# A change to a kernel

A Trainium2 kernel in Tile. Each change is traced through the code before it is run; then its result is given, and at the end why.

## The inputs

From the reference program:

~~~python
D_MODEL = 2048
BATCH = 1
SEQ = 256
DEPTH = 1
N_MEM = 256
D_MIX = D_MODEL
GROUP_W = D_MIX // 4
GLA_HEADS = 4
GLA_DV = GROUP_W // GLA_HEADS
GLA_DK = GLA_DV // 2
GLA_QK = GLA_HEADS * GLA_DK
GLA_V = GLA_HEADS * GLA_DV
GLA_RANK = 16
GLA_GATE_NORM = 16.0
GLA_CHUNK = 64
FNET_GROUPS = 4
FNET_CH = GROUP_W // FNET_GROUPS
HY_W = GROUP_W
HY_ORDER = 2
HY_BANDS = 16
HY_EMB = 2 * HY_BANDS + 1
HY_FFN = 64
HY_DECAY_SLOW = -math.log(1e-2) / 1.5
HY_DECAY_FAST = -math.log(1e-2) / 0.3
SC_W = GROUP_W
SHORT_W = 3
IN_SPLITS = (GLA_QK, GLA_QK, GLA_V, GLA_V, 2 * GLA_RANK, GROUP_W, 3 * HY_W, 3 * SC_W)
D_IN = 2 * GLA_QK + 2 * GLA_V + 2 * GLA_RANK + GROUP_W + 3 * HY_W + 3 * SC_W
XA_HEADS = 4
XA_HD = D_MODEL // XA_HEADS
D_FF = ((8 * D_MODEL // 3 + 255) // 256) * 256
EPS = 1e-6
DEPTH_2 = 2
CHUNK = 64
Q_BLOCK = 128
N_A = DEPTH_2 // 2
N_B = DEPTH_2 - N_A
CONV_E = D_MODEL
CONV_WIDTH = 31
DIFF_HEADS = 8
DIFF_HEAD_DIM = 128
DIFF_V = DIFF_HEADS * 2 * DIFF_HEAD_DIM
def setup_inputs(seed=0):
    out = dict(first_inputs(seed))
    for name, value in second_inputs(seed + 1).items():
        if name != "x":
            out[name + "_2"] = value
    return out
def setup_inputs(seed=0):
    import zlib
    import numpy as np
    out = dict(_drawn_inputs(seed))
    spreads = {}
    factors = {'gla_gk_b': 4.565,
     'gla_norm_g': 8.0,
     'hy_ffn_b1': 8.0,
     'hy_ffn_b2': 7.66,
     'hy_sin_freq': 8.0,
     'grp_norm_g': 3.203,
     'mem_norm_g': 8.0,
     'a_norm_g_2': 4.831,
     'a_dw_b_2': 2.892,
     'a_ln_g_2': 6.014,
     'a_ln_b_2': 6.394,
     'kv_norm_g_2': 5.857,
     'k_norm_g_2': 8.0,
     'b_norm_g_2': 6.071,
     'b_q_norm_g_2': 8.0,
     'b_subln_g_2': 8.0}
    for name, (base, spread) in spreads.items():
        noise = np.random.default_rng([zlib.crc32(name.encode()), seed]).standard_normal(out[name].shape)
        drawn = base * np.exp(spread * noise) if base else spread * noise
        out[name] = __import__('jax').numpy.asarray(drawn.astype(out[name].dtype))
    for name, factor in factors.items():
        out[name] = (out[name] * factor).astype(out[name].dtype)
    return out
~~~

## The kernel

This version passes the check below. Parts that the changes do not touch are left out, as marked.

~~~python
import math
from contextlib import ExitStack
import numpy as np
import concourse.bass as bass
import concourse.tile as tile
from concourse import mybir
from concourse._compat import with_exitstack
F32 = mybir.dt.float32
R32 = mybir.dt.float32r
I32 = mybir.dt.int32
AF = mybir.ActivationFunctionType
ALU = mybir.AluOpType
AX = mybir.AxisListType
P = 128
D = 2048
S = 256
DFF = 5632
EPS = 1e-6
TAPS = 31
NARROW = 2
LAM_INIT = 0.8 - 0.6 * math.exp(-0.3 * (2 - 1))
NEG = -3.0e38
IN_CHUNKS = (("hv", 2080), ("hx1", 2592), ("hx2", 3104), ("qk", 0), ("v", 512), ("g", 1024),
             ("f", 1568), ("sc", 4128), ("sh", 4640), ("sb", 3616))
LR0 = 1536
VEC = (("n0", 16), ("n1", 16), ("n2", 16), ("mem", 16), ("fin", 16), ("an", 16), ("kvn", 16), ("bn", 16),
       ("dwb", 16), ("lng", 16), ("lnb", 16), ("glag", 1), ("grp", 12), ("hyw", 36), ("scw", 12),
       ("kng", 1), ("qng", 1), ("subg", 2), ("hb1", 1), ("hb2", 1), ("hfr", 1), ("dww", TAPS * 16))
VOFF = {}
_o = 0
for _n, _c in VEC:
    VOFF[_n] = _o
    _o += _c
NVEC = _o
@with_exitstack
def two_block_kernel(ctx: ExitStack, tc: tile.TileContext, io: dict, dbg=None, stop=None):
    nc = tc.nc
    PS = bass.MemoryType.PSUM
    cpool = ctx.enter_context(tc.tile_pool(name="cpool", bufs=1))
    gpool = ctx.enter_context(tc.tile_pool(name="gpool", bufs=30))
    wpool = ctx.enter_context(tc.tile_pool(name="wpool", bufs=6))
    spool = ctx.enter_context(tc.tile_pool(name="spool", bufs=2))
    accp = ctx.enter_context(tc.tile_pool(name="accp", bufs=4, space=PS))
    auxp = ctx.enter_context(tc.tile_pool(name="auxp", bufs=4, space=PS))
    count = [0]
    def g(shape, dt=F32, name="g"):
        count[0] += 1
        return gpool.tile([P] + shape, dt, tag="g", name=f"{name}_{count[0]}")
    def small(shape, name, bufs=6):
        count[0] += 1
        return spool.tile([P] + shape, F32, tag=name, name=f"{name}_{count[0]}", bufs=bufs)
    def const(shape, name, dt=F32):
        return cpool.tile(shape, dt, tag=name, name=name)
    def act(out, in_, func=AF.Copy, **kw):
        nc.scalar.activation(out=out, in_=in_, func=func, **kw)
    def tt(out, a, b, op, eng=None):
        (eng or nc.vector).tensor_tensor(out=out, in0=a, in1=b, op=op)
    def stt(out, a, s, b, op0, op1):
        nc.vector.scalar_tensor_tensor(out=out, in0=a, scalar=s, in1=b, op0=op0, op1=op1)
    def ts(out, a, s1, op0, s2=None, op1=None):
        if op1 is None:
            nc.vector.tensor_scalar(out=out, in0=a, scalar1=s1, scalar2=None, op0=op0)
        else:
            nc.vector.tensor_scalar(out=out, in0=a, scalar1=s1, scalar2=s2, op0=op0, op1=op1)
    def mm(out, lhsT, rhs, start=True, stop=True):
        nc.tensor.matmul(out, lhsT=lhsT, rhs=rhs, start=start, stop=stop)
    def mm3(out, a, b, start=True, stop=True):
        mm(out, a[0], b[0], start, False)
        mm(out, a[0], b[1], False, False)
        mm(out, a[1], b[0], False, stop)
    def at_(pair, *idx):
        return tuple(x[idx] for x in pair)
    def tr(out, in_, n=P):
        nc.tensor.transpose(out, in_, ident[:n, :n])
    def rsqrt(out, t, name, pause=1):
        u = small(list(t.shape[1:]), "ru" + name)
        if pause:
            yield pause
        act(u, t, AF.Sqrt)
        if pause:
            yield pause
        nc.vector.reciprocal(out=out, in_=u)
        stt(u, out, -0.5, out, ALU.mult, ALU.mult)
        tt(u, u, t, ALU.mult)
        stt(out, u, 1.5, out, ALU.add, ALU.mult)
    def rstd(out, ss, n, name, pause=1):
        t = small(list(ss.shape[1:]), "rt" + name)
        ts(t, ss, 1.0 / n, ALU.mult, EPS, ALU.add)
        yield from rsqrt(out, t, name, pause)
    def sumsq(out, x):
        j = small([512], "junk", 1)
        act(j[:, : x.shape[-1]], x, AF.Square, accum_out=out)
    ident = const([P, P], "ident")
    vec = const([P, NVEC], "vec")
    negt = const([P, 2], "negt")
    ind = const([P, 2], "ind")
    hyw1 = const([33, 64], "hyw1")
    hyw2 = const([64, 64], "hyw2")
    ones = const([P, 1], "ones")
    neglam = const([P, 1], "neglam")
    ga = const([P, 16], "ga")
    r = {k: const([P, 2], "r_" + k) for k in ("x", "mem", "q", "qk", "f", "b")}
    r34 = const([P, 2, 2], "r_34")
    r["h3"], r["h34"] = r34[:, 0, :], r34[:, 1, :]
    def V(name, i=0, n=P):
        o = VOFF[name] + i
        return vec[:n, o : o + 1]
    tasks = []
    banks = [4]
    done = set()
    def spawn(gen, beside=False):
        tasks.append([gen, 0, beside])
    def take(n):
        while banks[0] < n:
            yield
        banks[0] -= n
        count[0] += 1
        return [auxp.tile([P, 512], F32, tag="aux", name=f"aux{count[0]}_{i}") for i in range(n)]
    def give(n):
        banks[0] += n
    def until(*names):
        while not all(n in done for n in names):
            yield
    def step():
        turns = 2 if "mixers" not in done else 3
        for t in list(tasks):
            if t[1] > 0:
                t[1] -= 1
                continue
            if t[2] and not turns:
                continue
            try:
                w = next(t[0])
                t[1] = (w or 1) - 1
                if w and t[2]:
                    turns -= 1
            except StopIteration:
                tasks.remove(t)
    LH = {}
    def transpose_chunk(ps, x):
        for b in range(2):
            pv = ps[b].rearrange("p (q t) -> p q t", q=2)
            for q in range(2):
                for t in range(2):
                    tr(pv[:, q, t * P : (t + 1) * P], x[:, t, (2 * b + q) * P : (2 * b + q + 1) * P])
    def split_from(name, j, srcs, gains=None):
        hi = g([4, S], R32, "hi")
        lo = g([4, S], R32, "lo")
        if gains is None:
            for b in range(2):
                h = hi[:, 2 * b : 2 * b + 2, :]
                act(h, srcs[b])
                tt(lo[:, 2 * b : 2 * b + 2, :], srcs[b], h.bitcast(F32), ALU.subtract)
        else:
            for k in range(4):
                src = srcs[k // 2][:, k % 2, :]
                act(hi[:, k, :], src, scale=gains[k])
                stt(lo[:, k, :], src, gains[k], hi[:, k, :].bitcast(F32), ALU.mult, ALU.subtract)
        LH[name, j] = (hi, lo)
    def parts_of(src, shape, name, gain=None, n=P):
        pair = g(shape, R32, name + "h"), g(shape, R32, name + "l")
        put_parts(pair, src, gain, n)
        return pair
    def put_parts(pair, src, gain=None, n=P):
        hi, lo = pair[0][:n], pair[1][:n]
        if gain is None:
            act(hi, src)
            tt(lo, src, hi.bitcast(F32), ALU.subtract)
        else:
            act(hi, src, scale=gain)
            stt(lo, src, gain, hi.bitcast(F32), ALU.mult, ALU.subtract)
    def halves(ps):
        return [p.rearrange("p (q t) -> p q t", q=2) for p in ps]
    def to_lhs(x, *targets):
        ps = yield from take(2)
        transpose_chunk(ps, x)
        for name, j, gains in targets:
            split_from(name, j, halves(ps), gains)
        give(2)
    units = []
    def chunk(lhs, w, kunits, done_cb, n=512):
        box = {}
        res = []
        for i, (j, u) in enumerate(kunits):
            res.append(dict(lhs=(lhs, j), w=w, u=u, box=box, first=i == 0, last=i == len(kunits) - 1,
                            cb=done_cb, n=n))
        return res
    def narrow(lhs, w, us, done_cb):
        box = {}
        return [dict(lhs=(lhs, 2 * i), w=w, u=u, box=box, first=i == 0, last=i == 1, cb=done_cb, n=256)
                for i, u in enumerate(us)]
    def pair_order(a, b):
        return a[:-1] + b[:-1] + a[-1:] + b[-1:]
    RAW, AHEAD = 3, 2
    WARM, ROWS0 = 14, 2
    CONV_STEP, LAG1, LAG2 = 13, 2, 2
    split_at = [0]
    dma_at = [0]
    raws = {}
    parts = {}
    def emit_dma(i):
        u = units[i]
        if i == 0:
            t = wpool.tile([P, 4, 512], F32, tag="raw", name="raw0", bufs=RAW)
            for h in range(2):
                nc.sync.dma_start(out=t[:, 2 * h : 2 * h + 2, :], in_=io[u["w"]][u["u"]][:, 2 * h : 2 * h + 2, :])
            raws[i] = t
            return
        if u["w"] == "lr":
            return
        t = wpool.tile([P, 4, 512], F32, tag="raw", name=f"raw{i}", bufs=RAW)
        nc.sync.dma_start(out=t, in_=io[u["w"]][u["u"]])
        raws[i] = t
    def emit_split(h):
        i, hf = divmod(h, 2)
        u = units[i]
        if dma_at[0] <= i:
            emit_dma(i)
            dma_at[0] = i + 1
        if u["w"] == "lr":
            if hf == 0:
                lrw = g([16, 32], name="lrw")
                nc.gpsimd.dma_start(out=lrw, in_=io["lrw"])
                ab = g([16, 2, 32], R32, name="lrs")
                act(ab[:, :, 0, :], lrw)
                tt(ab[:, :, 1, :], lrw, ab[:, :, 0, :].bitcast(F32), ALU.subtract)
                parts[i, 0] = ab
            return
        src = raws[i][:, 2 * hf : 2 * hf + 2, :]
        a = wpool.tile([P, 2, 512], R32, tag="wh", name=f"wh{h}")
        b = wpool.tile([P, 2, 512], R32, tag="wl", name=f"wl{h}")
        act(a, src)
        tt(b, src, a.bitcast(F32), ALU.subtract, u.get("eng"))
        parts[i, hf] = (a, b)
        if hf == 1:
            del raws[i]
    def ahead(h):
        h = min(h, 2 * len(units))
        while split_at[0] < h:
            emit_split(split_at[0])
            split_at[0] += 1
            i = split_at[0] // 2
            while dma_at[0] < min(i + RAW, len(units)):
                emit_dma(dma_at[0])
                dma_at[0] += 1
    def emit_mm(i, hf):
        u = units[i]
        box = u["box"]
        if u["first"] and hf == 0:
            box["ps"] = [accp.tile([P, 512], F32, tag="acc", name=f"acc{i}_{t}") for t in range(2)]
        ps = box["ps"]
        if u["w"] == "lr":
            if hf:
                return
            w = parts.pop((i, 0)).rearrange("p k a n -> p k (a n)")
            for k in range(16):
                for e, x in enumerate(LH["x", k // 4]):
                    mm(ps[0][:64, :S], w[:, k, :], x[:, k % 4, :], k + e == 0, k + e == 16)
            return
        wh, wl = parts.pop((i, hf))
        if u["n"] == 256:
            wh, wl = (w.rearrange("p k (a n) -> p (k a) n", a=2) for w in (wh, wl))
            ks = [(u["lhs"][1] + hf, q, q) for q in range(4)]
        else:
            ks = [(u["lhs"][1], 2 * hf + q, q) for q in range(2)]
        n = u["n"]
        for e, (j, k, q) in enumerate(ks):
            hi, lo = LH[u["lhs"][0], j]
            f = u["first"] and hf == 0 and e == 0
            l = u["last"] and hf == 1 and e == len(ks) - 1
            for t in range(2):
                o = ps[t][:, :n]
                a, b = hi[:, k, t * P : (t + 1) * P], lo[:, k, t * P : (t + 1) * P]
                mm(o, a, wh[:, q, :], f, False)
                mm(o, a, wl[:, q, :], False, False)
                mm(o, b, wh[:, q, :], False, l)
    def late(u):
        yield from until("r x")
        u["cb"](u["box"]["ps"])
    def run():
        for i, u in enumerate(units):
            l, j = u["lhs"]
            keys = [(l, j)] if u["n"] == 512 else [(l, j), (l, j + 1)] if u["n"] == 256 else [(l, k) for k in range(4)]
            n = 0
            while not all(k in LH for k in keys):
                step()
                n += 1
                assert n < 200, (keys, u["w"], i, [t[0].__name__ for t in tasks])
            for hf in range(2):
                emit_mm(i, hf)
                ahead(int(2 * i + hf + 1 + 2 * AHEAD))
            if u["last"]:
                if "r x" in done:
                    u["cb"](u["box"]["ps"])
                else:
                    spawn(late(u))
            step()
        n = 0
        while tasks:
            step()
            n += 1
            if stop is not None and n > 60:
                break
            assert n < 500, [t[0].__name__ for t in tasks]
    def scaled(ps, rr, func=AF.Copy, name="ev", n=512):
        o = g([2, n], name=name)
        for t in range(2):
            act(o[:, t, :], ps[t][:, :n], func, scale=rr[:, t : t + 1])
        return o
    X = {}
    MIX = {}
    def load_chunk(src, c, name):
        o = g([2, 512], name=name)
        nc.gpsimd.dma_start(out=o, in_=io[src].rearrange("(t p) d -> p t d", p=P)[:, :, c * 512 : (c + 1) * 512])
        return o
    class Rows:
        def __init__(self, key, eng):
            self.key, self.eng, self.acc = key, eng, None
        def add(self, raw):
            act(raw, raw, AF.Square)
            if self.acc is None:
                self.acc = raw
            else:
                tt(self.acc, self.acc, raw, ALU.add, self.eng)
        def finish(self):
            acc, key = self.acc, self.key
            for n in (2, 1):
                tt(acc[:, 0:n, :], acc[:, 0:n, :], acc[:, n : 2 * n, :], ALU.add, self.eng)
            yield 1
            (ps,) = yield from take(1)
            for t in range(2):
                mm(ps[:, t : t + 1], acc[:, 0, t * P : (t + 1) * P], ones)
            ss = small([2], "ss" + key, 1)
            nc.vector.tensor_copy(ss, ps[:, 0:2])
            give(1)
            yield from rstd(r[key], ss, D, key, 0 if key == "x" else 1)
            if key == "x":
                ts(r["qk"], r["x"], 0.125, ALU.mult)
                done.add("r x")
    def finish_stats(ss, out, n, key):
        s2 = small([2, 2], "s2" + key, 1)
        tt(s2, ss[:, 0:2, :], ss[:, 2:4, :], ALU.add)
        s1 = small([2], "s1" + key, 1)
        tt(s1, s2[:, 0, :], s2[:, 1, :], ALU.add)
        yield from rstd(out, s1, n, key)
    def load_rows(src, j, q=None):
        raw = g([4, S], name="raw" + src)
        (q or nc.gpsimd).dma_start(out=raw, in_=io[src][:, 4 * j : 4 * j + 4, :])
        return raw
    def operand(raw, name, gains, j):
        rv = raw.rearrange("p (a q) t -> p a q t", a=2)
        split_from(name, j, [rv[:, 0], rv[:, 1]], gains)
    def mem_operands():
        yield from until("in sc")
        rows = Rows("mem", nc.gpsimd)
        raws = [load_rows("memT", j) for j in range(2)]
        yield from until("in sh")
        for j in range(4):
            raw = raws.pop(0)
            operand(raw, "mem", [V("mem", 4 * j + k) for k in range(4)], j)
            rows.add(raw)
            if j < 2:
                raws.append(load_rows("memT", j + 2))
            yield 1
        yield from rows.finish()
    def mix_done(y, grp, gains):
        ss = small([2], "ssg%d" % grp, 1)
        for t in range(2):
            sumsq(ss[:, t : t + 1], y[:, t, :])
        yield 1
        rr = small([2], "rg%d" % grp, 1)
        yield from rstd(rr, ss, 512, "g%d" % grp)
        for t in range(2):
            act(y[:, t, :], y[:, t, :], scale=rr[:, t : t + 1])
        yield 1
        yield from to_lhs(y, ("mix", grp, gains))
    def short_conv(x, wname, wbase):
        ps = yield from take(2)
        transpose_chunk(ps, x)
        hv = halves(ps)
        y = g([4, S], name="scy")
        for k in range(4):
            w = [V(wname, (wbase + k) * 3 + j) for j in range(3)]
            src = hv[k // 2][:, k % 2, :]
            act(y[:, k, :], src, scale=w[1])
            stt(y[:, k, 1:S], src[:, 0 : S - 1], w[0], y[:, k, 1:S], ALU.mult, ALU.add)
            stt(y[:, k, 0 : S - 1], src[:, 1:S], w[2], y[:, k, 0 : S - 1], ALU.mult, ALU.add)
        give(2)
        yield 2
        ps = yield from take(2)
        for t in range(2):
            for k in range(4):
                tr(ps[t][:, k * P : (k + 1) * P], y[:, k, t * P : (t + 1) * P])
        return ps
    def hyena_short(i):
        n = ("hv", "hx1", "hx2")[i]
        yield 1
        ps = yield from short_conv(MIX.pop(n), "hyw", 4 * i)
        o = g([2, 512], name=n + "c")
        for t in range(2):
            act(o[:, t, :], ps[t])
        give(2)
        MIX[n + "c"] = o
        done.add(n + "c")
    def reduce_sin(out, x, n):
        k = g([S], name="sk")
        magic = 12582912.0
        ts(k[:n], x, 1.0 / (2 * math.pi), ALU.mult, magic, ALU.add)
        ts(k[:n], k[:n], magic, ALU.subtract)
        c1 = 6.28125
        c2 = float(np.float32(2 * math.pi - c1).view(np.uint32) & np.uint32(0xFFFFF000))
        c2 = float(np.array([int(c2)], np.uint32).view(np.float32)[0])
        c3 = 2 * math.pi - c1 - c2
        for c in (c1, c2, c3):
            stt(x, k[:n], -c, x, ALU.mult, ALU.add)
        lim = 3.1415925
        ts(x, x, lim, ALU.min, -lim, ALU.max)
        act(out, x, AF.Sin)
    def hyena_filter():
        def loaded(shape, name, src, n=P):
            raw = g(shape, name=name)
            nc.sync.dma_start(out=raw[:n], in_=src)
            yield 2
            return parts_of(raw[:n], shape, name, n=n)
        featT = g([S], name="featT")
        nc.sync.dma_start(out=featT[:33], in_=io["featT"])
        w3 = []
        for o in range(2):
            w3.append((yield from loaded([2, 512], "hyw3", io["hyw3"][:, o], 64)))
        hprev = None
        for layer in range(2):
            (ps,) = yield from take(1)
            if layer == 0:
                mm(ps[:64, :S], hyw1, featT[:33])
            else:
                mm(ps[:64, :S], hyw2, hprev[:64])
            x = g([S], name="sx")
            ts(x[:64], ps[:64, :S], V("hb1" if layer == 0 else "hb2", 0, 64), ALU.add, V("hfr", 0, 64), ALU.mult)
            give(1)
            h = g([S], name="sh")
            reduce_sin(h[:64], x[:64], 64)
            hprev = h
            yield 1
        hp = parts_of(hprev[:64], [S], "shp", n=64)
        fqs = g([2, 512], name="fq")
        fz = yield from loaded([2, 512], "fz", io["fz"])
        MIX["fz"] = fz
        for o in range(2):
            dec = g([2, 512], name="dec")
            nc.sync.dma_start(out=dec, in_=io["decay"][o : o + 1, :].partition_broadcast(P))
            sk = small([512], "skip", 1)
            nc.sync.dma_start(out=sk[0:1], in_=io["skip"][o : o + 1, :])
            yield 2
            act(dec, dec, AF.Abs)
            hh = [g([2, 512], name="hh%d" % d) for d in range(2)]
            for d in range(2):
                ps = yield from take(2)
                for t in range(2):
                    mm3(ps[t], at_(hp, slice(0, 64), slice(t * P, (t + 1) * P)), at_(w3[o], slice(0, 64), d))
                for t in range(2):
                    act(hh[d][:, t, :], dec[:, d, :], AF.Exp, scale=negt[:, t : t + 1])
                    tt(hh[d][:, t, :], ps[t], hh[d][:, t, :], ALU.mult)
                give(2)
                yield 1
            nc.vector.memset(hh[1][0:1, 0, :], 0.0)
            a = g([2, 512], name="fa")
            tt(a, hh[0], hh[1], ALU.add)
            tt(a[0:1, 0, :], a[0:1, 0, :], sk[0:1], ALU.add)
            tt(hh[1], hh[0], hh[1], ALU.subtract)
            ap = parts_of(a, [2, 512], "fa")
            yield 1
            dp = parts_of(hh[1], [2, 512], "fd")
            yield 1
            fre = g([2, 512], name="fre")
            fp = g([2, 512], name="fp")
            fq = fqs[:, o, :]
            def freq(ps, c0, x):
                for k in range(2):
                    mm3(ps, at_(fz, slice(None), k, slice(c0, c0 + P)), at_(x, slice(None), k), k == 0, k == 1)
            for b in range(2):
                ps = yield from take(2)
                freq(ps[0], b * P, ap)
                freq(ps[1], 256 + b * P, dp)
                act(fre[:, b, :], ps[0])
                act(fp[:, b, :], ps[1])
                if b == 0:
                    act(fq, ps[0])
                    nc.vector.memset(fp[0:1, 0, :], 0.0)
                give(2)
                yield 1
            (ps,) = yield from take(1)
            freq(ps, 256, ap)
            act(fq[0:1, :], ps[0:1, :])
            give(1)
            MIX["filt", o] = (fre, fp, fq)
            done.add("filt%d" % o)
            yield 1
            if o == 0:
                MIX["iz"] = yield from loaded([4, S], "iz", io["iz"])
                done.add("iz")
    def long_conv(z, o):
        fre, fp, fq = MIX.pop(("filt", o))
        fz = MIX["fz"]
        zp = parts_of(z, [2, 512], "z")
        yield from until("iz")
        iz = MIX["iz"]
        out = yield from take(2)
        yield 1
        for b in range(2):
            ps = yield from take(2)
            for q in range(2):
                for k in range(2):
                    mm3(ps[q], at_(fz, slice(None), k, slice(q * 256 + b * P, q * 256 + (b + 1) * P)),
                        at_(zp, slice(None), k), k == 0, k == 1)
            yr = g([2, 512], name="yraw")
            tmp = g([2, 512], name="ytmp")
            tt(yr[:, 0, :], ps[0], fre[:, b, :], ALU.mult)
            tt(yr[:, 1, :], ps[0], fp[:, b, :], ALU.mult)
            tt(tmp[:, 0, :], ps[1], fp[:, b, :], ALU.mult)
            tt(tmp[:, 1, :], ps[1], fq if b == 0 else fre[:, b, :], ALU.mult)
            give(2)
            tt(yr[:, 0, :], yr[:, 0, :], tmp[:, 0, :], ALU.subtract)
            tt(yr[:, 1, :], yr[:, 1, :], tmp[:, 1, :], ALU.add)
            yield 1
            yp = parts_of(yr, [2, 512], "yp")
            yield 1
            for t in range(2):
                for q in range(2):
                    mm3(out[t], at_(iz, slice(None), 2 * q + b, slice(t * P, (t + 1) * P)), at_(yp, slice(None), q),
                        b + q == 0, b + q == 2)
        return out
    def hyena():
        yield from until("hvc", "hx1c", "filt0")
        ps = yield from long_conv(MIX.pop("hvc"), 0)
        x1 = MIX.pop("hx1c")
        for t in range(2):
            tt(x1[:, t, :], ps[t], x1[:, t, :], ALU.mult)
        give(2)
        yield from until("hx2c", "filt1")
        ps = yield from long_conv(x1, 1)
        x2 = MIX.pop("hx2c")
        for t in range(2):
            tt(x2[:, t, :], ps[t], x2[:, t, :], ALU.mult)
        give(2)
        MIX.pop("fz")
        MIX.pop("iz")
        done.add("hyena")
        yield from mix_done(x2, 2, [V("grp", 4 + k) for k in range(4)])
    def gla():
        yield from until("gla in", "hyena")
        gl = g([8, P], name="gl")
        nc.sync.dma_start(out=gl, in_=io["gl"])
        gkw = g([2, 512], name="gkw")
        nc.sync.dma_start(out=gkw[:64, 0, :], in_=io["gkw"])
        nc.sync.dma_start(out=gkw[:, 1, :], in_=io["gkb"].partition_broadcast(P))
        yield 2
        glm, gmask = gl[:, 0:6], gl[:, 6:8]
        glr = g([6, P], R32, "glr")
        act(glr, glm)
        indr = small([2], "indr", 1).bitcast(R32)
        act(indr, ind)
        qk, v, sg, lr = (MIX.pop(k) for k in ("qk", "v", "g", "lr"))
        ps = yield from take(2)
        gk = g([2, 512], name="gk")
# ... lines 565 to 595 left out
        def times(kind, src, t):
            ev = e[kind][:, t, :].rearrange("p (h d k) -> p h d k", h=4, d=2)
            tt(ev, ev, src[:, t].unsqueeze(2).to_broadcast([P, 4, 2, 64]), ALU.mult)
        for t in range(2):
            gv = [x[:, t, :].rearrange("p (h d k) -> p h d k", h=4, d=2) for x in gp]
            for m in range(3):
# ... lines 602 to 611 left out
                elif m == 1:
                    act(e["eb"][:, t, :], ps, AF.Exp)
                    times("eb", q4, t)
                else:
                    act(e["el"][:, t, :], ps, AF.Exp)
                    times("el", k4, t)
# ... lines 618 to 620 left out
        def S_(n):
            return st[n // 2][:, n % 2, :]
# ... lines 623 to 723 left out
    def shortconv():
        p = MIX.pop("sp")
        yield 1
        ps = yield from short_conv(p, "scw", 0)
        y = g([2, 512], name="yd")
        for t in range(2):
            act(y[:, t, :], ps[t])
        give(2)
        yield from until("in sb")
        tt(y, y, MIX.pop("sb"), ALU.mult)
        yield 1
        yield from mix_done(y, 3, [V("grp", 8 + k) for k in range(4)])
    def in_done(name):
        def cb(ps):
            rx = r["x"]
            if name == "g":
                MIX[name] = scaled(ps, rx, AF.Silu, name)
                done.add("gla in")
            elif name == "qk":
                o = g([2, 512], name="qk")
# ... lines 744 to 751 left out
            elif name == "sh":
# ... lines 753 to 756 left out
                spawn(shortconv(), True)
            else:
                MIX[name] = scaled(ps, rx, name=name)
            if name in ("hv", "hx1", "hx2"):
                spawn(hyena_short(("hv", "hx1", "hx2").index(name)), True)
            if name == "f":
                spawn(fnet(), True)
            done.add("in " + name)
        return cb
    for c, (name, _) in enumerate(IN_CHUNKS):
        units += chunk("x", "w_in", [(j, 4 * c + j) for j in range(4)], in_done(name))
        if name == "qk":
            units += [dict(lhs=("x", 0), w="lr", u=0, box={}, first=True, last=True, cb=in_done("lr"), n=32)]
    KT, VM = {}, {}
    def key_done(h):
        def task(k):
            yield 1
            ps = yield from take(2)
            transpose_chunk(ps, k)
            o = g([4, S], name="KT")
            for b in range(2):
                act(o[:, 2 * b : 2 * b + 2, :], halves(ps)[b])
            give(2)
            KT[h] = o
        def cb(ps):
            spawn(task(scaled(ps, r["mem"], name="k")))
        return cb
    def val_done(h):
        def cb(ps):
            VM[h] = scaled(ps, r["mem"], name="VM")
        return cb
    for c in range(8):
        units += chunk("mem", "w_xkv", [(j, 4 * c + j) for j in range(4)], key_done(c) if c < 4 else val_done(c - 4))
    SSX = {}
    def residual(key, nxt, j):
        def task():
            yield 1
            for t in range(2):
                sumsq(SSX[key][:, j, t : t + 1], X[j][:, t, :])
            yield from to_lhs(X[j], *nxt(j))
            if j == 3:
                yield from finish_stats(SSX[key], r[key], D, key)
                if key == "q":
                    done.add("mixers")
                    ts(r["qk"], r["q"], 512 ** -0.5, ALU.mult)
        def cb(ps):
            if j == 0:
                SSX[key] = small([4, 2], "ss" + key, 1)
            for t in range(2):
                tt(X[j][:, t, :], X[j][:, t, :], ps[t], ALU.add)
            spawn(task())
        return cb
    def load_x():
        for c in range(4):
            X[c] = load_chunk("x", c, "X")
            yield 1
    def out_first(ps):
        pass
    MIXORD = (2, 1, 3, 0)
# ... lines 816 to 862 left out
    def q_done(h):
        def cb(ps):
            spawn(head(h, scaled(ps, r["qk"], name="q")))
        return cb
# ... lines 867 to 871 left out
    GU = {}
    def gate_done(j):
        def cb(ps):
            GU[j] = scaled(ps, r["f"], AF.Silu, "gate")
        return cb
    def up_done(j):
        def task():
            yield 1
            yield from to_lhs(GU.pop(j), ("act", j, None))
        def cb(ps):
            for t in range(2):
                stt(GU[j][:, t, :], ps[t], r["f"][:, t : t + 1], GU[j][:, t, :], ALU.mult, ALU.mult)
            spawn(task())
        return cb
    def gate_up(j):
        return (chunk("ff", "w_gate_up", [(k, 4 * j + k) for k in range(4)], gate_done(j))
                + chunk("ff", "w_gate_up", [(k, 4 * (11 + j) + k) for k in range(4)], up_done(j)))
    def add_only(c):
        def cb(ps):
            for t in range(2):
                tt(X[c][:, t, :], X[c][:, t, :], ps[t], ALU.add)
        return cb
# ... lines 894 to 919 left out
        def cb(ps):
            if c == 0:
                SSX["h3"] = small([4, 2], "ssh3", 1)
                SSX["h34"] = small([4, 2], "ssh34", 1)
            for t in range(2):
                tt(X[c][:, t, :], X[c][:, t, :], ps[t], ALU.add)
            spawn(task())
# ... lines 927 to 935 left out
    CV, ZT = {}, {}
    bst = small([2, 8, 6], "bst", 1)
    def a_done(c, n=512):
        def cb(ps):
            CV["a", c] = scaled(ps, r["h34"], name="a", n=n)
        return cb
    YQ = []
    conv_busy = [0]
    def conv_load(y, c0):
        (ps,) = yield from take(1)
        pv = ps.rearrange("p (q t) -> p q t", q=2)
        for q in range(2):
            for t in range(2):
                tr(pv[:, q, t * P : (t + 1) * P], y[:, t, c0 + q * P : c0 + (q + 1) * P])
        return pv
    def conv_feed():
        for i in range(8):
            while ("y", i) not in CV:
                yield
            if i < 2 * NARROW or i % 2 == 0:
                yield LAG1
            while len(YQ) > 1:
                yield 1
            y, c0 = CV.pop(("y", i))
            pv = yield from conv_load(y, c0)
            YQ.append((i // 2, i % 2, pv))
    def conv():
        left = CONV_STEP
        for n in range(8):
            while not YQ:
                yield 1
                left = CONV_STEP
# ... lines 968 to 973 left out
            for s in range(1, TAPS):
                for q in range(2):
                    if not left:
                        yield 1
                        left = CONV_STEP
# ... lines 979 to 985 left out
    def conv_back(c, half, acc):
        yield LAG2 if c + half < 4 else 1
        (ps,) = yield from take(1)
        if half == 0:
# ... lines 990 to 998 left out
        give(1)
        done.add("conv%d" % (2 * c + half))
    def b_done(c, n=512):
        def cb(ps):
            s = scaled(ps, r["h34"], AF.Sigmoid, "sig", n)
            a = CV.pop(("a", c))
            tt(a, a, s, ALU.mult)
            for i in range(n // 256):
                CV["y", c + i] = (a, 256 * i)
        return cb
    def z_done(c):
        def task(z):
            yield 1
            ps = yield from take(2)
            transpose_chunk(ps, z)
            o = g([4, S], name="zT")
            for b in range(2):
                act(o[:, 2 * b : 2 * b + 2, :], halves(ps)[b])
            give(2)
            ZT[c] = o
        def cb(ps):
            spawn(task(scaled(ps, r["h34"], AF.Silu, "z")))
        return cb
    def layer_norm():
        yield from until(*["conv%d" % c for c in range(8)])
        mv = small([2, 2], "mv", 1)
        for t in range(2):
# ... lines 1026 to 1033 left out
        for c in range(5):
            if c < 4:
# ... lines 1036 to 1040 left out
                give(2)
                while c not in ZT:
                    yield 1
                tt(o, o, ZT.pop(c), ALU.mult)
            if prev is not None:
                ov = prev.rearrange("p (a q) t -> p a q t", a=2)
                split_from("ao", c - 1, [ov[:, 0], ov[:, 1]])
# ... lines 1048 to 1059 left out
    def kvb(j):
        return [("kv", j, [V("kvn", 4 * j + k) for k in range(4)]), ("b", j, [V("bn", 4 * j + k) for k in range(4)])]
    for c in range(4):
        units += chunk("ao", "a_w_out", [(j, 4 * c + j) for j in range(4)], residual("b", kvb, c))
    KB, VB, QB, OB = {}, {}, {}, {}
    def lam():
        bl = g([2, 2, P], name="bl")
        nc.gpsimd.dma_start(out=bl, in_=io["lam"].partition_broadcast(P))
        yield 1
        tt(bl[:, :, 0, :], bl[:, :, 0, :], bl[:, :, 1, :], ALU.mult)
        s = small([2], "lams", 1)
        nc.vector.tensor_reduce(out=s, in_=bl[:, :, 0, :], axis=AX.X, op=ALU.add)
        act(s, s, AF.Exp)
        tt(neglam, s[:, 1:2], s[:, 0:1], ALU.subtract)
        ts(neglam, neglam, LAM_INIT, ALU.subtract)
    def qk_done(c, into, gain, scale):
        def task(x):
# ... lines 1077 to 1089 left out
            if into is QB:
                o = g([4, S], R32, "qTh"), g([4, S], R32, "qTl")
                for b in range(2):
                    put_parts(at_(o, slice(None), slice(2 * b, 2 * b + 2)), halves(ps)[b], gain)
            else:
                o = g([4, S], name="kT")
                for b in range(2):
# ... lines 1097 to 1101 left out
        def cb(ps):
            spawn(task(scaled(ps, r["b"], name="qk")), True)
        return cb
    def vb_done(c):
        def cb(ps):
            VB[c] = scaled(ps, r["b"], name="VB")
        return cb
    def diff_pair(c):
        q, k = QB.pop(c), parts_of(KB.pop(c), [4, S], "kp")
        o = g([2, 512], name="ob")
        left = [2]
        yield 1
        v = []
        spawn(diff_head(c, 0, q, k, v, o, left), True)
        yield 2
        spawn(diff_head(c, 1, q, k, v, o, left), True)
        v += parts_of(VB.pop(c), [2, 512], "vp")
    def diff_head(c, hh, q, k, v, o, left):
# ... lines 1120 to 1166 left out
        left[0] -= 1
        if not left[0]:
            OB[c] = o
    def zb_done(c):
        def task(z):
            while c not in OB:
                yield 1
            o = OB.pop(c)
            tt(o, o, z, ALU.mult)
            yield 1
            yield from to_lhs(o, ("bo", c, [V("subg", k % 2) for k in range(4)]))
        def cb(ps):
            spawn(task(scaled(ps, r["b"], AF.Silu, "zb")))
        return cb
# ... lines 1181 to 1188 left out
    def last_done(c):
        def cb(ps):
            ov = io["out"].rearrange("(t p) d -> p t d", p=P)
            for t in range(2):
                tt(X[c][:, t, :], X[c][:, t, :], ps[t], ALU.add)
                nc.sync.dma_start(out=ov[:, t, c * 512 : (c + 1) * 512], in_=X[c][:, t, :])
        return cb
    bo = [chunk("bo", "b_w_out", [(j, 4 * c + j) for j in range(4)], last_done(c)) for c in range(4)]
    units += pair_order(bo[0], bo[1]) + bo[2] + bo[3]
    def at(n, gen, beside=False):
        def later():
            yield n
            yield from gen
        spawn(later(), beside)
    if stop is not None:
        del units[stop:]
    with tc.manual_schedule():
# ... lines 1206 to 1210 left out
        wps = auxp.tile([P, 512], F32, tag="aux", name="warm")
# ... lines 1212 to 1224 left out
        def starts():
            nc.sync.dma_start(out=vec[:, n0 + 16 :], in_=io["vec"][:, n0 + 16 :])
            for t, n in ((ident, "ident"), (negt, "negt"), (ind, "ind"), (hyw1, "hyw1"), (hyw2, "hyw2")):
                nc.sync.dma_start(out=t, in_=io[n])
            rows = Rows("x", nc.vector)
            yield ROWS0
            for j in range(4):
                rows.add(xr[j])
                if j == 1:
                    yield 1
            yield from rows.finish()
            tt(ga, vec[:, VOFF["fin"] : VOFF["fin"] + 16], vec[:, VOFF["an"] : VOFF["an"] + 16], ALU.mult)
# ... lines 1237 to 1246 left out
        run()
        if dbg is not None:
            dbg(locals())
def _units(w, cols=None):
    k, n = w.shape
    return np.ascontiguousarray(
        w.reshape(k // 512, 4, P, n // 512, 512).transpose(3, 0, 2, 1, 4)).reshape(-1, P, 4, 512)
def _col(v):
    return v.reshape(-1, P).T
# ... lines 1256 to 1291 left out
def _arrays(inp):
    a = {k: np.asarray(v) for k, v in inp.items()}
    o = {}
    x, mem = a["x"][0], a["mem"][0]
    o["x"], o["mem"] = x, mem
    for n, v in (("xT", x), ("memT", mem)):
        o[n] = np.ascontiguousarray(v.T.reshape(16, P, S).transpose(1, 0, 2))
    w = a["w_in"][0]
# ... lines 1300 to 1310 left out
    def put(name, v):
        vec[: v.shape[0], VOFF[name] : VOFF[name] + v.shape[1]] = v
    ng = a["norm_g"][0]
    for i in range(3):
        put("n%d" % i, _col(ng[i]))
    for n, k in (("mem", "mem_norm_g"), ("fin", "final_norm_g"), ("an", "a_norm_g_2"), ("kvn", "kv_norm_g_2"),
                 ("bn", "b_norm_g_2"), ("dwb", "a_dw_b_2"), ("lng", "a_ln_g_2"), ("lnb", "a_ln_b_2"),
                 ("glag", "gla_norm_g"), ("grp", "grp_norm_g"), ("kng", "k_norm_g_2"), ("qng", "b_q_norm_g_2"),
# ... lines 1319 to 1341 left out
def kernel(**inputs):
    import concourse.bacc as _bacc
    from concourse.bass_utils import run_bass_kernel_spmd as _run
    arrays = _arrays(inputs)
    nc = _bacc.Bacc("TRN2", target_bir_lowering=False, num_devices=1)
    io = {n: nc.dram_tensor(f"in_{n}_dram", v.shape, mybir.dt.from_np(v.dtype), kind="ExternalInput").ap()
          for n, v in arrays.items()}
    io["out"] = nc.dram_tensor("out_0_dram", (S, D), F32, kind="ExternalOutput").ap()
    with tile.TileContext(nc) as tc:
        two_block_kernel(tc, io)
    r = _run(nc, [{f"in_{n}_dram": v for n, v in arrays.items()}], core_ids=[0])
    return r.results[0]["out_0_dram"].reshape(1, S, D)
~~~

## The check

Each version is built for the chip and then run in the instruction-level simulator with its race detector on. The run must end, and the outputs must be finite and agree with the reference within bounds. A version can fail by a data race, a semaphore race, a deadlock, NaN or inf, wrong values, a read of memory that it has not written, or a refusal by the build. The simulator fills memory that was never written with NaN and refuses most reads of bytes that still belong to an earlier tile. Tile gives a tile its slot at its first write; tiles of one tag take their slots in the order in which the code first writes them, while other ready work may be reordered; a deadlock over slots is found when the kernel is built.

## Change 1, to the kernel above

~~~diff
--- before.py
+++ after.py
@@ -192,6 +192,7 @@
     def pair_order(a, b):
         return a[:-1] + b[:-1] + a[-1:] + b[-1:]
     RAW, AHEAD = 3, 2
+    MEMY = (1, 2)
     WARM, ROWS0 = 14, 2
     CONV_STEP, LAG1, LAG2 = 13, 2, 2
     split_at = [0]
@@ -326,7 +327,7 @@
             acc, key = self.acc, self.key
             for n in (2, 1):
                 tt(acc[:, 0:n, :], acc[:, 0:n, :], acc[:, n : 2 * n, :], ALU.add, self.eng)
-            yield 1
+            yield 1 if key == "x" else MEMY[1]
             (ps,) = yield from take(1)
             for t in range(2):
                 mm(ps[:, t : t + 1], acc[:, 0, t * P : (t + 1) * P], ones)
@@ -361,7 +362,7 @@
             rows.add(raw)
             if j < 2:
                 raws.append(load_rows("memT", j + 2))
-            yield 1
+            yield MEMY[0]
         yield from rows.finish()
     def mix_done(y, grp, gains):
         ss = small([2], "ssg%d" % grp, 1)
~~~

### Trace

1. Hunks.
 - Hunk 1 adds the Python tuple `MEMY = (1, 2)` next to `RAW, AHEAD`. It touches no buffer.
 - Hunk 2, in `Rows.finish`: `yield 1` becomes `yield 1 if key == "x" else MEMY[1]`. It sits between the folds of `acc` and `take(1)`, and so before the write of `r[key]`.
 - Hunk 3, in `mem_operands`: `yield 1` becomes `yield MEMY[0]`, after each of the four row groups.

2. Do the names resolve? `MEMY` is a local of `two_block_kernel`, assigned before any generator runs, and `finish` reaches it by closure. `key` is bound by `acc, key = self.acc, self.key`. The conditional binds inside the yield, so "x" yields 1 and "mem" yields 2. Hunk 3 yields `MEMY[0]`, which is 1 as before, and changes nothing.

3. What does a yield of 2 cost? `step` sets `t[1] = (w or 1) - 1`. A 1 leaves 0, so the task resumes at the next step. A 2 leaves 1, so the next step only decrements and the one after resumes. All of `finish` after the fold for "mem" therefore moves one step later: the `ones` matmuls, `ss`, and `rstd` into `r["mem"]`.

4. Who reads `r["mem"]`? `key_done(c)` has `spawn(task(scaled(ps, r["mem"], name="k")))`. The argument `scaled(...)` is evaluated inside the callback, so its two activations with `scale=rr[:, t : t + 1]` are emitted there, not in the spawned task. `val_done` does the same later. Question: does any wait tie that callback to `rows.finish()`? `run` waits only for `keys`, here `("mem", j)` in `LH`, and then tests `"r x" in done`. Only the "x" branch of `finish` adds a done name. No printed line waits for the mem statistic, so the count of steps must supply the order.

5. Unit order. `IN_CHUNKS` ends with "sc", "sh", "sb", four units each. The loop `for c in range(8): units += chunk("mem", "w_xkv", ...)` is the next append to `units`. So four "sb" units follow "sh", then mem units u0 to u3 of chunk 0. Each unit runs `emit_mm`, its callback if last, then `step()`.

6. The count before the change, from the callback that adds "in sh":
 - S0, after the last sh unit: j=0, with `split_from` giving `LH["mem", 0]`.
 - S1, sb unit 0: j=1. S2, sb unit 1: j=2. S3, sb unit 2: j=3.
 - S4, sb unit 3: `finish` folds `acc`, then yields 1.
 - S5, after u0: `take(1)`, matmuls, `ss`, `give`, `ts(t, ...)`, then the first pause.
 - S6, after u1: the Sqrt, then the second pause.
 - S7, after u2: `reciprocal(out=out, in_=u)` and the final `stt` write `r["mem"]`.
 - u3: matmuls, then the callback reads `r["mem"]`.
 The passing code has the write in the last step before the read, with no spare step.

7. The same count after the change. S4 folds and yields 2. S5 only decrements. S6 does the matmuls and `ts(t, ...)`. S7 does the Sqrt. u3 then emits its matmuls and `key_done(0)` reads `r["mem"]`. The reciprocal that first writes the tile comes in S8, after that callback.

8. Can extra steps hide the shift? `run` adds steps only while a key is missing from `LH`. `("mem", 0)` to `("mem", 3)` exist by S3, before u0, so no extra step occurs. A wait for banks in `take`, or a skipped turn if the task was spawned with `beside`, only moves the write further back. The spawn of `mem_operands` is not printed; starting it later cannot help either. Parts of `in_done` are left out, but `done.add("in " + name)` stands printed at its end.

9. Does another line write `r["mem"]` earlier? It comes from `const([P, 2], "r_" + k)` in a pool of one buffer, and the only printed write is through `rstd(r[key], ...)`. Can the build reorder the read behind the write? The body runs under `manual_schedule`, and dependencies are taken from accesses in the order written: a read emitted first cannot depend on a later write. It would read bytes that nothing has written.

10. Remaining places. The `aux` bank is taken one step later but is still paired with `give(1)`. `raw` and `acc` live one step longer in tag "g" of 30 slots; the exact occupancy depends on left-out tasks, so no finding comes from it. The "x" path is unchanged.

11. Weighing. The early read of `r["mem"]` in `key_done(0)` follows from the printed step counts and does not depend on timing on the chip. Any NaN carried into the keys would come after it. The forecast is a read of memory never written; the residual doubt lies in the unprinted start-up lines.

Verdict before the run: it reads memory that it has not written, or goes out of bounds (chance of passing: 9 in 100).

### Result

The version read memory that it had not written, or went out of bounds.

~~~text
RuntimeError: Attempt to read data for sbuf tensor r_mem_83 (id: 16) accessed memory that's uninitialized
~~~

## Trying a fix

Step 7 found this: `r_mem_83` is `r["mem"]`, read in `key_done(0)` one step before `rstd` writes it. The repair can regain one step before that read. Dropping the loop's yield before `finish` supplies it and keeps the pause of `MEMY[1]`.

~~~diff
--- before.py
+++ after.py
@@ -363,5 +363,6 @@
             if j < 2:
                 raws.append(load_rows("memT", j + 2))
-            yield MEMY[0]
+            if j < 3:
+                yield MEMY[0]
         yield from rows.finish()
     def mix_done(y, grp, gains):
~~~

The folds move to S3 and yield 2, S4 only decrements, and S5, S6 and S7 hold the matmuls, the Sqrt and the final write, as in the passing kernel. That precedes `key_done(0)` after u3. Tile lifetimes and bank turns stay the same. The margin is still no spare step, and if the task was spawned with `beside`, S4 leaves a turn to another task, a small risk. Chance of passing: 91 in 100.

The patched version passed the check.

The run confirms that the write of `r["mem"]` now precedes its first read; the patched version was not run on a chip. The patch cures the fault by count and keeps the pause of `MEMY[1]`, but gives up the yield after the last row group, so the folds share S3 with the last `rows.add`. No wait guards the order. `run` and `late`, which know only `"r x"`, are the place for a done name for mem.

## Why change 1 failed

A read emitted before its tile's first writer gets no dependency on that writer; the rule comes from Tile's tracking of accesses in the order written. Before the change only the count of steps protected the read: the final write fell in the step after mem unit u2, ahead of u3's callback, and no done name stood between them.

A chip (not run) would scale key chunk 0 by whatever bytes the tile held, since the program itself puts the read before the write.

The trace in hindsight. The forecast was right. Steps 6 and 7 decided it, with step 4's remark that `scaled(...)` runs inside the callback. The patched version bears out the count: with the matmuls back in S5 and the final write in S7, it passes. One detail of step 10 is wrong and does not bear on the verdict: of the `raw` tiles only the first, which is `acc` itself, lives one step longer, because the others are last read in `rows.add`, before the moved yield. The count assumes that the spawn of `mem_operands`, in left-out lines, leaves it running when "in sh" is added and that no turn is lost; step 8 notes that any loss only delays the write. The failing result settles the doubt about the unprinted start-up lines: no earlier write of `r["mem"]` hides there.

To carry over. When a change alters a `yield` count in a generator that writes a shared tile, find each reader emitted outside that generator and check whether a done name or another wait orders it; if only steps do, recount them up to the first read.
